# A change to a kernel

A Trainium2 kernel in raw Bass. Each change is traced through the code before it is run; then its result is given, and at the end why.

## The inputs

From the reference program:

~~~python
D_MODEL = 1024
BATCH = 1
SEQ = 1024
DEPTH = 1
A_HEADS = 4
A_QK_DIM = 64
A_WIDTH = A_HEADS * 2 * A_QK_DIM
Q_BLOCK = 128
N_BUCKETS = 32
MAX_DISTANCE = 128
B_HEADS = 4
B_HEAD_DIM = 64
B_WIDTH = B_HEADS * B_HEAD_DIM
B_DECAY_LORA = 64
B_AAA_LORA = 64
B_GATE_LORA = 128
B_LNX_EPS = 64e-5
C_GROUPS = 4
C_GROUP_DIM = 64
C_WIDTH = C_GROUPS * C_GROUP_DIM
CHUNK = 128
A_COLS = 3 * A_WIDTH
B_COLS = 3 * B_WIDTH + B_DECAY_LORA + B_AAA_LORA + B_GATE_LORA
C_COLS = 2 * C_WIDTH
IN_COLS = A_COLS + B_COLS + C_COLS
MIX_WIDTH = A_WIDTH + B_WIDTH + C_WIDTH
N_EXPERTS = 64
TOP_K = 8
N_GROUPS = 8
TOPK_GROUPS = 4
EXPERTS_PER_GROUP = N_EXPERTS // N_GROUPS
D_EXPERT = 256
D_SHARED = 256
ROUTED_SCALE = 2.5
EXPERT_BLOCK = 256
RMS_EPS = 1e-6
kernel_name = 'hybrid_diffattn_rwkv7_gmlp_moe_block'
~~~

The reference program's inputs, by name, type and shape:

~~~text
x: float32 [1, 1024, 1024]
c: float32 [1, 1024]
w_ada: float32 [1, 1024, 6144]
b_ada: float32 [1, 6144]
norm_pre_mix: float32 [1, 1024]
norm_post_mix: float32 [1, 1024]
norm_pre_ffn: float32 [1, 1024]
norm_post_ffn: float32 [1, 1024]
w_in: float32 [1, 1024, 3072]
w_out: float32 [1, 1024, 1024]
rel_bias_table: float32 [32, 4]
diff_lambda: float32 [1, 4, 64]
diff_subln: float32 [1, 128]
rwkv_mu: float32 [1, 1024]
rwkv_w0: float32 [1, 256]
rwkv_w2: float32 [1, 64, 256]
rwkv_a0: float32 [1, 256]
rwkv_a2: float32 [1, 64, 256]
rwkv_g2: float32 [1, 128, 256]
rwkv_k_k: float32 [1, 256]
rwkv_k_a: float32 [1, 256]
rwkv_r_k: float32 [1, 4, 64]
rwkv_lnx_g: float32 [1, 256]
rwkv_lnx_b: float32 [1, 256]
gmlp_ln_g: float32 [1, 256]
gmlp_ln_b: float32 [1, 256]
gmlp_w_s: float32 [1, 4, 128, 128]
gmlp_b_s: float32 [1, 4, 128]
router_w: float32 [1, 1024, 64]
router_bias: float32 [1, 64]
exp_w1: float32 [1, 64, 1024, 256]
exp_w3: float32 [1, 64, 1024, 256]
exp_w2: float32 [1, 64, 256, 1024]
shared_w1: float32 [1, 1024, 256]
shared_w3: float32 [1, 1024, 256]
shared_w2: float32 [1, 256, 1024]
~~~

## The kernel

This version passes the check below. Parts that the changes do not touch are left out, as marked.

~~~python
import concourse.bass as bass
from concourse import mybir
from contextlib import ExitStack
import math
import numpy as np
F32 = mybir.dt.float32
F32R = mybir.dt.float32r
ALU = mybir.AluOpType
ACT = mybir.ActivationFunctionType
AX = mybir.AxisListType
P = 128
D = 1024
S = 1024
NT = S // P
KC = D // P
BANK = 512
AH, AQK = 4, 64
# ... lines 18 to 22 left out
A_COLS, B_COLS = 3 * AW, 3 * BW + 64 + 64 + 128
# ... lines 24 to 31 left out
class Steps:
    def __init__(self, eng, sem):
        self.eng, self.sem, self.n = eng, sem, 0
# ... lines 35 to 38 left out
    def restart(self):
        self.eng.sem_inc(self.sem, 1)
        self.eng.sem_clear(self.sem)
        self.n = 0
def project(nc, io, dr, keep):
# ... lines 44 to 47 left out
    HALF = 2 * D
    GELU_AT = lambda t: 5 + 4 * t
    ADA_AT = [u for u in range(5, 6 * UNITS) if u % 5 in (0, 2, 4)][:2 * KC]
    with ExitStack() as ctx:
        sb = lambda n, s, dt=F32: ctx.enter_context(nc.sbuf_tensor(n, s, dt))
        spent = keep["spent"]
        def sem(n):
            spent.append(ctx.enter_context(nc.semaphore(n)))
            return spent[-1]
        hT = [sb(f"hT_{n}", [P, KC, S], F32R) for n in ("high", "low")]
        hT_at = (nc.sbuf_base + 31) // 32 * 32 - 2 * KC * S * 4
        w_at = hT_at + 2 * KC * S * 4
        w_raw = [sb(f"w_raw{j}", [P, KC, BANK]) for j in range(2)]
        w_high = [sb(f"w_in_high{j}", [P, KC, BANK], F32R) for j in range(2)]
        w_low = [nc.alloc_sbuf_tensor_at(f"w_in_low{j}", [P, KC, BANK], F32R, offset=w_at + j * KC * BANK * 4) for j in range(2)]
        acc = [sb(f"ada_sum{j}", [P, HALF]) for j in range(2)]
# ... lines 64 to 77 left out
        ada_first = [nc.alloc_sbuf_tensor_at(f"w_ada{n}", [P, HALF], F32, offset=hT_at + n * HALF * 4) for n in range(KC)]
# ... lines 79 to 83 left out
        table_b = nc.alloc_sbuf_tensor_at("table_b", [N_BUCKETS + 1, AH, P], F32, offset=BIAS_AT)
        oh = nc.alloc_sbuf_tensor_at("onehot", [N_BUCKETS + 1, 3 * P], F32, offset=flat_at)
        table = nc.alloc_sbuf_tensor_at("table", [N_BUCKETS + 1, AH], F32, offset=flat_at + 3 * P * 4)
        full = [acc[0][:, n * BANK:(n + 1) * BANK] for n in (2, 3, 0, 1)]
        h_bank = lambda b, k: bank[6 + k % 2] if b and k >= 4 else bank[4 + k % 4]
        bias_rows = acc[0][:, 0:AH * 3 * P].rearrange("p (h n) -> p h n", h=AH)
# ... lines 90 to 100 left out
        x_rstd, xn_ready, x_mm, hT_high, hT_low = sem("x_rstd"), [sem(f"xn_ready{b}") for b in range(2)], sem("x_mm"), sem("hT_high_done"), sem("hT_low_done")
# ... lines 102 to 116 left out
        def _(sp):
# ... lines 118 to 146 left out
            sp.wait_ge(x_mm, 2 * KC)
# ... lines 148 to 166 left out
            for h in range(AH):
                src = bass.AP(by_dist.tensor, h * P * 3 * P + P - 1, [[3 * P - 1, P], [1, 2 * P]])
# ... lines 169 to 175 left out
        def _(pool):
# ... lines 177 to 189 left out
            pool.wait_ge(x_mm, KC)
# ... lines 191 to 200 left out
        def _(act):
# ... lines 202 to 205 left out
            def split(g, i):
                act.wait_ge(w_in[g % 2][i], g // 2 * 16 + 16)
                act.copy(w_high[g % 2][:, pieces[i], :], w_raw[g % 2][:, pieces[i], :]).then_inc(high_done, 1)
            def x_squares(t):
                act.wait_ge(x_in[t], 16)
                step.then(act.activation(acc[1][:, 0:D], x[t], ACT.Square, accum_out=xs[:, 0, t:t + 1]))
# ... lines 212 to 223 left out
            for b in range(2):
                for k in range(KC):
                    if b == 0:
                        act.wait_ge(mod_ready, 1 + k // 4)
                    act.wait_ge(x_mm, b * KC + k + 1)
# ... lines 229 to 282 left out
        def _(dve):
# ... lines 284 to 297 left out
            def ada_add(part, k, src):
                a = acc[part % 2][:]
# ... lines 300 to 305 left out
            def ada_first_add(n, cs, k):
                a, src = acc[0][:, cs], ada_first[k][:, cs]
# ... lines 308 to 314 left out
            def low(g, i):
                dve.wait_ge(high_done, g * 4 + i + 1)
                tt(w_low[g % 2][:, pieces[i], :], w_raw[g % 2][:, pieces[i], :], w_high[g % 2][:, pieces[i], :], ALU.subtract).then_inc(low_done, 1)
# ... lines 318 to 434 left out
        def _(pe):
# ... lines 436 to 439 left out
            def first_column_sums(part, ps):
                for n in range((part.stop - part.start) // P):
                    at = part.start + n * P
                    q = mm(ps[:, n:n + 1], acc[0][:, at:at + P], one[:], start=True, stop=True)
                q.then_inc(ada_mm, 1)
            def column_sums(part, ps, at):
                pe.wait_ge(ada_sum, part * KC)
                for n in range(2 * KC):
                    q = mm(ps[:, at + n:at + n + 1], acc[part % 2][:, n * P:(n + 1) * P], one[:], start=True, stop=True)
                q.then_inc(ada_mm, 1)
            def transpose_x(b, k):
# ... lines 451 to 455 left out
                q.then_inc(x_mm, 1)
# ... lines 457 to 464 left out
            def unit_step(u, k):
                g, n = u // UNITS, u % UNITS
                w = (w_high[g % 2], w_low[g % 2])
# ... lines 468 to 509 left out
                    if t == 1:
                        pe.wait_ge(wsT_done, 1)
                    pe.wait_ge(v_ready, t)
                    if t > 1:
                        pe.wait_ge(yc_ready, t - 1)
                    for c in range(CG):
                        q = mm(ps_s[:, c * CD:(c + 1) * CD], w_sT[:, c, :], z[:, t - 1, CW + c * CD:CW + (c + 1) * CD], start=True, stop=True)
                    q.then_inc(sv_mm, 1)
                if u == 3 * UNITS - 1:
                    column_sums(1, ps_m, 0)
                if u == 5 * UNITS - 1:
                    column_sums(2, ps_m, 2 * KC)
                if u == 5 * UNITS + 3:
                    pe.wait_ge(mod_ready, 3)
                    pe.transpose(ps_m[0:4 * KC, P:2 * P], mod[:], ident[:]).then_inc(mod_T, 1)
                if 5 * UNITS <= u < 5 * UNITS + AH:
                    h = u - 5 * UNITS
                    if h == 0:
                        pe.wait_ge(table_done, 2)
                        pe.wait_ge(yc_ready, NT)
                    else:
                        pe.wait_ge(bias_rows_ready, h)
                    mm(ps_s[:, 0:3 * P], table_b[:, h, :], oh[:], start=True, stop=True).then_inc(bias_mm, 1)
def load_exp_and_ln(nc, act):
    act.add_instruction(mybir.InstLoadActFuncSet(act_func_set_id=EXP_AND_LN, name=nc.get_next_instruction_name(),
                                                 engine=mybir.EngineType.Activation))
def attend(nc, io, dr, keep):
    with ExitStack() as ctx:
        sb = lambda n, s: ctx.enter_context(nc.sbuf_tensor(n, s, F32))
        cleared, keep["spent"] = keep["spent"], []
        spent = keep["spent"]
        def sem(n):
            spent.append(ctx.enter_context(nc.semaphore(n)))
            return spent[-1]
        ident, qT, kT, v, bias = keep["ident"], keep["qT"], keep["kT"], keep["v"], keep["bias"]
        lp, lam = sb("lambda_par", [P, 4, AQK]), sb("lambda", [P, 4])
        gain = sb("subln", [P, 2 * AQK])
        p = [[sb(f"p{b}{m}", [P, (S, S // 2)[b]]) for m in range(2)] for b in range(2)]
        attn = [sb(f"attn{b}", [P, (S, S // 2)[b]]) for b in range(2)]
        aT = [sb(f"attnT{b}", [P, (NT, NT // 2)[b], P]) for b in range(2)]
# ... lines 550 to 555 stand in the diff
        ps_t, ps_o = (ctx.enter_context(nc.psum_tensor(n, [P, BANK], F32)) for n in ("ps_attnT", "ps_o"))
        consts_in, lam_dot, lam_exp, dve_step, act_step = (sem(n) for n in (
            "att_consts_in", "lam_dot", "lam_exp", "att_dve_step", "att_act_step"))
# ... lines 559 to 564 stand in the diff
        N = len(ITEMS)
        halves = lambda n: [(a, min(a + 4, n + 1)) for a in range(0, n + 1, 4)]
        halves_to = lambda i: sum(len(halves(n)) for _, n in ITEMS[:i])
        block = ctx.enter_context(nc.Block())
        @block.gpsimd
        def _(pool):
            for s in cleared:
                pool.sem_clear(s)
        @block.sync
        def _(sp):
            sp.dma_start(lp[:], io["diff_lambda"].rearrange("l a b -> l (a b)").partition_broadcast(P)).then_inc(consts_in, 16)
            sp.dma_start(gain[:], io["diff_subln"][0:1, :].partition_broadcast(P)).then_inc(consts_in, 16)
# ... lines 577 to 588 stand in the diff
            step = Steps(act, act_step)
            def exponentials(i):
                L = (ITEMS[i][1] + 1) * P
                act.wait_ge(s_max, i + 1)
                if i >= 2:
                    act.wait_ge(a_ready, i - 1)
                for m in range(2):
                    q = act.activation(p[i % 2][m][:, 0:L], ps_s[i % 2][:, m, 0:L], ACT.Exp, bias=st[i % 4][:, m:m + 1],
                                       accum_out=st[i % 4][:, 2 + m:3 + m])
                q.then_inc(s_exp, 1)
            def copy_half(i, x):
                a, z = halves(ITEMS[i][1])[x]
                act.wait_ge(t_mm, halves_to(i) + x + 1)
                if i >= 2:
                    act.wait_ge(o_mm, i - 1)
                act.copy(aT[i % 2][:, a:z, :], ps_t[:, 0:(z - a) * P].rearrange("p (a n) -> p a n", n=P)).then_inc(t_read, 1)
            def stats(i):
                s = st[i % 4]
                act.wait_ge(o_mm, i + 1)
                act.activation(s[:, 5:6], s[:, 2:3], ACT.Square, scale=math.sqrt(RMS_EPS))
                step.then(act.activation(junk[:], ps_o[:, 0:P], ACT.Square, accum_out=s[:, 8:9]))
                step.then(act.activation(s[:, 9:10], s[:, 8:9], ACT.Ln, scale=1.0 / P, bias=s[:, 5:6]))
                act.activation(s[:, 10:11], s[:, 9:10], ACT.Exp, scale=-0.5).then_inc(o_rstd, 1)
            for r in range(N + 3):
                if 2 <= r < N + 2:
                    copy_half(r - 2, 0)
                if r >= 3:
                    stats(r - 3)
                if 2 <= r < N + 2 and ITEMS[r - 2][1] >= 4:
                    copy_half(r - 2, 1)
                if r < N:
                    exponentials(r)
                if r == 0:
                    act.wait_ge(lam_dot, 1)
                    act.activation(lam[:, 2:4], lam[:, 0:2], ACT.Exp).then_inc(lam_exp, 1)
        @block.vector
# ... lines 625 to 630 stand in the diff
                h, n = ITEMS[i]
                L = (n + 1) * P
                w = min(L, 2 * P)
                dve.wait_ge(s_mm, i + 1)
                if i >= 4:
                    dve.wait_ge(o_ready, i - 3)
                near = ps_s[i % 2][:, :, L - w:L]
                step.then(tt(near, near, bias[:, h, 2 * P - w:2 * P].unsqueeze(1).to_broadcast([P, 2, w]), ALU.add))
                dve.tensor_reduce(st[i % 4][:, 0:2], ps_s[i % 2][:, :, 0:L], AX.X, ALU.max, negate=True).then_inc(s_max, 1)
            def lambdas():
                dve.wait_ge(consts_in, 32)
                step.then(tt(lp[:, 0, :], lp[:, 0, :], lp[:, 1, :], ALU.mult))
                step.then(tt(lp[:, 2, :], lp[:, 2, :], lp[:, 3, :], ALU.mult))
                step.then(dve.tensor_reduce(lam[:, 0:1], lp[:, 0, :], AX.X, ALU.add))
                dve.tensor_reduce(lam[:, 1:2], lp[:, 2, :], AX.X, ALU.add).then_inc(lam_dot, 1)
                step.then(ts(gain[:], gain[:], 1.0 - LAMBDA_INIT, None, ALU.mult))
                dve.wait_ge(lam_exp, 1)
                step.then(tt(lam[:, 0:1], lam[:, 3:4], lam[:, 2:3], ALU.subtract))
                step.then(ts(lam[:, 0:1], lam[:, 0:1], -LAMBDA_INIT, None, ALU.add))
            def combine(i):
                L, s, a = (ITEMS[i][1] + 1) * P, st[i % 4], attn[i % 2]
                dve.wait_ge(s_exp, i + 1)
                if i >= 2:
                    dve.wait_ge(t_mm, halves_to(i - 1))
                step.then(dve.reciprocal(s[:, 4:5], s[:, 3:4]))
                step.then(stt(s[:, 4:5], s[:, 2:3], lam[:, 0:1], s[:, 4:5], ALU.mult, ALU.mult))
                stt(a[:, 0:L], p[i % 2][1][:, 0:L], s[:, 4:5], p[i % 2][0][:, 0:L], ALU.mult, ALU.add).then_inc(a_ready, 1)
            def normed(i):
                dve.wait_ge(o_rstd, i + 1)
                if i >= 2:
                    dve.wait_ge(o_out[i % 2], 16 * (i // 2))
                stt(o[i % 2][:], ps_o[:, 0:P], st[i % 4][:, 10:11], gain[:], ALU.mult, ALU.mult).then_inc(o_ready, 1)
            for r in range(N + 3):
                if r < N:
                    row_max(r)
                if r == 0:
                    lambdas()
                if r >= 3:
                    normed(r - 3)
                if 1 <= r <= N:
# ... lines 671 to 712 left out
class Chunk:
    def __init__(self, sb, j):
# ... lines 715 to 725 left out
        self.ys, self.yq, self.yo = f("y", BW), f("y_sq", BW), f("y_out", BW)
# ... lines 727 to 737 left out
def rwkv(nc, io, dr, keep):
    HALF = math.exp(-0.5)
    with ExitStack() as ctx:
        sb = lambda n, s: ctx.enter_context(nc.sbuf_tensor(n, s, F32))
        cleared, keep["spent"] = keep["spent"], []
        spent = keep["spent"]
        def sem(n):
            spent.append(ctx.enter_context(nc.semaphore(n)))
            return spent[-1]
# ... lines 747 to 763 left out
        y_out = [sem(f"y_out{j}") for j in range(2)]
# ... lines 765 to 772 left out
        ta_mm, taT_ready, U_mm, U_ready, state_mm, state_ready, Y_mm, y_copy, y_var, y_rstd, y_ready = (sem(n) for n in (
            "ta_mm", "taT_ready", "U_mm", "U_ready", "state_mm", "state_ready", "Y_mm", "y_copy", "y_var", "y_rstd", "y_ready"))
# ... lines 775 to 791 left out
        at_mm = lambda c, k, e: (c * 7 + k) * 2 + e + 1
# ... lines 793 to 799 left out
        def _(sp):
            sp.wait_ge(keep["rwkv_in"], 16 * 14)
            sp.sem_inc(ready, 1)
            def store(c):
                sp.wait_ge(y_ready, c + 1)
                sp.dma_start(dr["ymix"][c * P:(c + 1) * P, AW:AW + BW], chunk[c % 2].yo[:]).then_inc(y_out[c % 2], 16)
# ... lines 806 to 808 left out
            for t in range(2):
                sp.wait_ge(y_out[t], 16)
# ... lines 811 to 814 left out
            for j in range(2):
                sp.wait_ge(y_out[j], 16 * NT // 2)
        @block.gpsimd
        def _(pool):
# ... lines 819 to 832 left out
            def bonus_value(c):
                w = chunk[c % 2]
                pool.wait_ge(bonus, c + 1)
                if c >= 2:
                    pool.wait_ge(y_ready, c - 1)
# ... lines 838 to 849 left out
        def _(act):
# ... lines 851 to 856 left out
            def copy_pow(c, k, e):
                dst = (pow2, pow4, pow8, None, pow2, pow4)[k]
                act.wait_ge(inv_mm, at_mm(c, k, e))
# ... lines 860 to 887 left out
            def copy_y(c):
                act.wait_ge(Y_mm, c + 1)
                if c >= 2:
                    act.wait_ge(y_ready, c - 1)
# ... lines 892 to 921 left out
            def copy_gate(c):
                act.wait_ge(lora_mm, c + 1)
                if c >= 6:
                    act.wait_ge(y_ready, c - 5)
# ... lines 926 to 989 left out
        def _(dve):
# ... lines 991 to 998 left out
            dve.sem_inc(state_ready, 1)
            dve.wait_ge(ready, 1)
            def add(c, k, e):
                w = chunk[c % 2]
                dst, src = (w.inv[:, heads(e), :], sums(e)) if k < 4 else (rhs_half(w, e), rhs_sums(e))
                dve.wait_ge(inv_mm, at_mm(c, k, e))
# ... lines 1005 to 1100 left out
            def y_final(c):
# ... lines 1102 to 1106 left out
                if c >= 2:
                    dve.wait_ge(y_out[c % 2], c // 2 * 16)
                tt(w.yo[:], w.ys[:], w.vb[:], ALU.add).then_inc(y_ready, 1)
# ... lines 1110 to 1385 left out
BLOCKS = E + (S * TOP_K - E) // P
# ... lines 1387 to 1392 left out
LISTS = S // P
# ... lines 1394 to 1411 left out
def norm_route_experts(nc, io, dr, keep, out):
    with ExitStack() as ctx:
        ends = {}
        def sb(n, s, dt=F32):
            made = ctx.enter_context(nc.sbuf_tensor(n, s, dt))
            ends[n] = nc.sbuf_base
            return made
        sem = lambda n: ctx.enter_context(nc.semaphore(n))
# ... lines 1420 to 1426 left out
        slot1_at = keep["parts_at"] + KC * D * 4
        post, scale, shift = (nc.alloc_sbuf_tensor_at(n, [P, D], F32, offset=slot1_at + j * D * 4) for j, n in enumerate(("post_scale", "scale2", "shift2")))
        e_bias = sb("router_bias", [P, E])
        ones, strict, before = sb("ones", [P, P]), sb("strict", [P, P]), sb("group_before", [P, NG, NG])
# ... lines 1431 to 1438 left out
        part = lambda n, s, offset: nc.alloc_sbuf_tensor_at(n, s, F32R, offset=offset)
        row_at = lambda n: ends[n] - D * 4
        w_out_s = [part("w_out_high", [P, KC, D], keep["parts_at"]), part("w_out_low", [P, KC, D], W_OUT_AT)]
# ... lines 1442 to 1446 left out
        cnt, more, nblk, end, ind, nbc = sb("counts", [E, 1]), sb("more", [E, 8]), sb("n_blocks", [E, 1]), sb("end", [E, 1]), sb("ended", [E, NB]), sb("nbc", [E, P])
# ... lines 1448 to 1450 left out
        consts_in, weights_in, zero_done, zero_out, dve_step, act_step = (sem(n) for n in (
# ... lines 1452 to 1456 left out
        half_mm, yT_mm, proj_mm, up_mm, hT_mm, pos_mm, route_mm, aT_mm, down_mm = (sem(n) for n in (
# ... lines 1458 to 1479 left out
        def _(sp):
# ... lines 1481 to 1497 left out
            sp.wait_ge(zero_done, 1)
            sp.dma_start(dr["h2"][S:S + P, 0:D], lane[0].ysh[:]).then_inc(zero_out, 16)
            sp.dma_start(dr["h2"][S:S + P, D:], lane[0].ysh[:, 0:E]).then_inc(zero_out, 16)
            sp.dma_start(dr["acc"][S:S + P, :], lane[0].ysh[:]).then_inc(zero_out, 16)
            sp.dma_start(dr["lists"], io["c_lists"]).then_inc(lists_in, 16)
            for r in range(-1, NT + 2):
# ... lines 1504 to 1525 left out
                if r >= 2:
                    t = r - 2
                    sp.wait_ge(ysh_done, 2 * t + 2)
                    sp.dma_start(dr["acc"][rows(t), :], lane[t % 2].ysh[:]).then_inc(acc_out[t % 2], 16)
            for landed in (*x2_out, *h2_out):
                sp.wait_ge(landed, nth(NT))
            sp.wait_ge(zero_out, 48)
# ... lines 1533 to 1536 left out
        def _(pool):
# ... lines 1538 to 1542 left out
            for t in range(NT):
                w = lane[t % 2]
                pool.wait_ge(pos_done, t + 1)
                for n in range(TOP_K):
                    pool.indirect_dma_start(flat, bass.IndirectOffsetOnAxis(ap=w.dest[:, n:n + 1], axis=0), ids[:, t:t + 1], None).then_inc(lists_out[t % 2], 16)
# ... lines 1548 to 1552 left out
            pool.indirect_dma_start(list_rows[:], None, dr["lists"], bass.IndirectOffsetOnAxis(ap=row[:], axis=0)).then_inc(rows_in, 16)
# ... lines 1554 to 1559 left out
            for n in range(4):
                pool.wait_ge(idx_ready, n + 1)
                pool.indirect_dma_start(keep["xg"][n][:], None, dr["h2"], bass.IndirectOffsetOnAxis(ap=idx[n][:], axis=0),
                                         bounds_check=S - 1, oob_is_err=False).then_inc(xg_in[n], 16)
            stage["gpsimd"](pool)
        @block.scalar
        def _(act):
# ... lines 1567 to 1591 left out
            def h_copy(t):
                w = lane[t % 2]
                act.wait_ge(hT_mm, t + 1)
                if t >= 2:
                    act.wait_ge(up_mm, t - 1)
# ... lines 1597 to 1611 left out
            def shared_out(t):
                w = lane[t % 2]
                if t == 0:
                    act.wait_ge(zero_out, 48)
# ... lines 1616 to 1620 left out
            def split_first():
                act.wait_ge(w13_in[0], 64)
                for which, k in PIECES:
                    act.copy(stage["w13_s"][0][0][:, which, k], stage["w13"][:, 0, which, k]).then_inc(stage["w_high"], 1)
# ... lines 1625 to 1670 left out
        def _(dve):
            step = Steps(dve, dve_step)
            tt, ts, stt = dve.tensor_tensor, dve.tensor_scalar, dve.scalar_tensor_tensor
            dve.memset(lane[0].ysh[:], 0.0).then_inc(zero_done, 1)
# ... lines 1675 to 1711 left out
            def shared_arg(t):
                w = lane[t % 2]
                dve.wait_ge(up_mm, t + 1)
# ... lines 1715 to 1808 left out
            def split_first(pieces):
                for n in pieces:
                    which, k = PIECES[n]
                    dve.wait_ge(stage["w_high"], n + 1)
                    tt(stage["w13_s"][0][1][:, which, k], stage["w13"][:, 0, which, k], stage["w13_s"][0][0][:, which, k],
                       ALU.subtract).then_inc(stage["w_low"], 1)
# ... lines 1815 to 1891 left out
        def _(pe):
# ... lines 1893 to 1936 left out
            def up(t, steps):
# ... lines 1938 to 1950 left out
                if steps[-1] == KC - 1:
                    q.then_inc(up_mm, 1)
# ... lines 1953 to 2038 left out
            pe.wait_ge(rows_in, 16)
            pe.transpose(ps_c[:, 0:P], list_rows[:], ident[:]).then_inc(rows_T, 1)
            stage["tensor"](pe)
def experts(nc, io, dr, keep, out, ctx):
    I32 = mybir.dt.int32
    DE = D + E
    sem = lambda n: ctx.enter_context(nc.semaphore(n))
    ident, tab, lists, tab_done, x2_out = keep["ident"], keep["tab"], keep["list_ids"], keep["tab_done"], keep["x2_out"]
    raw = keep["w_experts"]
    w13 = raw[:, :, 0:2 * KC * F].rearrange("p s (a k f) -> p s a k f", a=2, k=KC)
    w2 = raw[:, :, 2 * KC * F:].rearrange("p s (k d) -> p s k d", k=FC)
    def at(n, s, offset, dt=F32):
        return nc.alloc_sbuf_tensor_at(n, s, dt, offset=offset)
    idx, xg, acc_out = keep["idx"], keep["xg"], keep["acc_out"]
    row = DE * 4
    xg01, xg23 = XG_AT[0], XG_AT[2]
    w2_low = at("w2_low", [P, 2, BANK], xg01 + 2 * row, F32R)
    w2_high = [at(f"w2_high{n}", [P, BANK], xg01 + 2 * row + (2 + n) * BANK * 4, F32R) for n in range(2)]
    sg = at("act", [P, F], xg01 + 2 * row + 4 * BANK * 4)
    y1_at = xg01 + 2 * row + 4 * BANK * 4 + F * 4
    half1 = y1_at + 2 * D * 4
    small = xg23 + 2 * row + 5 * D * 4
    xT = [at("xT_high", [P, KC, P], y1_at + D * 4, F32R), at("xT_low", [P, KC, P], small - D * 4, F32R)]
    w13_s = [[at(f"w13_{n}0", [P, 2, KC, F], W_OUT_AT + j * 4 * D * 4, F32R) for j, n in enumerate(("high", "low"))],
             [at("w13_high1", [P, 2, KC, F], half1, F32R), at("w13_low1", [P, 2, KC, F], xg23 + 2 * row, F32R)]]
    y = [at("y_rows0", [P, D], half1 + 4 * D * 4), at("y_rows1", [P, D], y1_at)]
    assert half1 + 5 * D * 4 <= xg23
    aT_s = [at("actT_high", [P, P], W_OUT_AT + 8 * D * 4, F32R), at("actT_low", [P, P], small, F32R)]
    wslot = [at(f"slot_w{j}", [P, 1], small + P * 4 + j * 32) for j in range(4)]
    sidx = [at(f"scatter_idx{j}", [P, 1], small + P * 4 + (4 + j) * 32, I32) for j in range(4)]
    assert small + P * 4 + 8 * 32 <= W_OUT_AT and W_OUT_AT + 8 * D * 4 + P * 4 <= 224 * 1024
    aT = keep["upper"]
    w2_s = [[w2_high[n][:], w2_low[:, n]] for n in range(2)]
    PASSES = ((0, 0), (0, 1), (1, 0))
    PIECES = [(which, slice(half * KC // 2, (half + 1) * KC // 2)) for which in range(2) for half in range(2)]
    bank = keep["rbank"]
    ps_x, ps_y, ps_h, ps_a = bank[0:2], bank[2:4], bank[4], bank[5:5 + FC]
    held = sem("held")
    w13_in, w2_in = keep["w13_in"], keep["w2_in"]
    w13_ready, w2_ready, dve_step = sem("w13_ready"), sem("w2_ready"), sem("e_dve_step")
# ... lines 2079 to 2094 stand in the diff
    def entry(eng, which, n, hi):
        return eng.value_load(tab[0:1, which, bass.ds(n, 1)], min_val=0, max_val=hi)
    def sync(sp):
        def load(e, s, turn, after):
            if after is not None:
                sp.wait_ge(w_low, sp.value_load(tab[0:1, 3, bass.ds(after, 1)], min_val=4, max_val=4 * BLOCKS))
            if after is not None or s >= PREFETCHED:
                load_up(sp, io, keep, e, s)
            if after is not None or s:
                before = (s - 1) % SLOTS
                sp.wait_ge(w2_in[before], turn * 32 + (32 if s else 0))
                sp.sem_inc(w2_ready, 1)
            if after is not None:
                sp.wait_ge(dn_mm, sp.value_load(tab[0:1, 2, bass.ds(after, 1)], min_val=1, max_val=BLOCKS) + 1)
            if after is not None or s >= PREFETCHED:
                load_down(sp, io, keep, e, s)
            sp.wait_ge(w13_in[s], turn * 64 + 64)
            sp.sem_inc(w13_ready, 1)
        for s in range(SLOTS):
            load(s, s, 0, None)
        sp.wait_ge(tab_done, 1)
        with sp.Fori(1, E // SLOTS) as i:
            for s in range(SLOTS):
                load(i * SLOTS + s, s, i, i * SLOTS + s - SLOTS)
        sp.wait_ge(w2_in[SLOTS - 1], E // SLOTS * 32)
        sp.sem_inc(w2_ready, 1)
        for half in range(2):
            sp.wait_ge(w_low, sp.value_load(tab[0:1, 3, E - SLOTS + 1 + half:E - SLOTS + 2 + half], min_val=4, max_val=4 * BLOCKS))
            for t in range(4 * half, 4 * half + 4):
# ... lines 2124 to 2132 stand in the diff
        sp.wait_ge(outs, 16 * NT)
# ... lines 2134 to 2140 stand in the diff
            pool.indirect_dma_start(xg[j][:], None, dr["h2"], bass.IndirectOffsetOnAxis(ap=idx[j][:], axis=0),
                                     bounds_check=S - 1, oob_is_err=False).then_inc(xg_in[j], 16)
        for j in range(2):
            pool.wait_ge(acc_out[j], 8 * NT)
        with pool.Fori(0, TURNS) as i:
            with pool.If(nb > i * 4):
                for j in range(4):
                    b = i * 4 + j
# ... lines 2149 to 2161 stand in the diff
        act.sem_inc(y_ready, 1)
        def x_copy(n):
            act.wait_ge(x_mm, n + 1)
            act.copy(xT[0][:, 0:4, :], ps_x[0][:].rearrange("p (k n) -> p k n", k=4))
            act.copy(xT[0][:, 4:8, :], ps_x[1][:].rearrange("p (k n) -> p k n", k=4)).then_inc(x_copied, 1)
        def split(n, par, pieces):
            e, w = entry(act, 0, n, E - 1), entry(act, 1, n, SLOTS - 1)
            act.wait_ge(w13_ready, e + 1)
            for which, k in pieces:
                act.copy(w13_s[par][0][:, which, k], w13[:, bass.ds(w, 1), which, k].squeeze(1)).then_inc(w_high, 1)
        def down_operands(n):
            act.wait_ge(at_mm, n + 1)
            act.copy(aT_s[0][:], ps_a[1][:, 0:P]).then_inc(aT_high, 1)
            e, w = entry(act, 0, n, E - 1), entry(act, 1, n, SLOTS - 1)
            act.wait_ge(w2_ready, e + 1)
            for half in range(2):
                act.copy(w2_s[half][0], w2[:, bass.ds(w, 1), 1, half * BANK:(half + 1) * BANK].squeeze(1)).then_inc(d_high, 1)
        def silu(n):
            act.wait_ge(up_mm, n + 1)
            act.activation(sg[:], ps_h[:, 0:F], ACT.Silu).then_inc(silu_done, 1)
        x_copy(0)
        act.wait_ge(x2_out[1], 8 * NT)
        split(1, 1, PIECES)
        act.wait_ge(acc_out[0], 8 * NT)
        silu(0)
        x_copy(1)
        split(2, 0, PIECES[:2])
        act.wait_ge(acc_out[1], 8 * NT)
        with act.Fori(0, TURNS) as i:
            with act.If(nb > i * 4):
                for j in range(4):
                    b = i * 4 + j
                    down_operands(b)
                    split(b + 2, j % 2, PIECES[2:])
                    act.wait_ge(act_ready, b + 1)
                    silu(b + 1)
                    x_copy(b + 2)
                    split(b + 3, (j + 1) % 2, PIECES[:2])
                    act.wait_ge(y_free, b + 3)
                    act.wait_ge(dn_mm, b + 2)
                    act.copy(y[j % 2][:, 0:BANK], ps_y[0][:])
                    act.copy(y[j % 2][:, BANK:], ps_y[1][:]).then_inc(y_ready, 1)
        load_exp_and_ln(nc, act)
# ... lines 2205 to 2211 stand in the diff
    def vector(dve):
        step = Steps(dve, dve_step)
        dve.wait_ge(tab_done, 1)
        nb = n_blocks(dve)
        def index(n, j):
            dve.tensor_copy(idx[j][:], lists[:, bass.ds(n, 1)]).then_inc(idx_ready, 1)
        def split_rest(n, par, pieces):
            w = entry(dve, 1, n, SLOTS - 1)
            for m in pieces:
                which, k = PIECES[m]
                dve.wait_ge(w_high, n * 4 + m + 1)
                dve.tensor_tensor(w13_s[par][1][:, which, k], w13[:, bass.ds(w, 1), which, k].squeeze(1),
                                  w13_s[par][0][:, which, k], ALU.subtract).then_inc(w_low, 1)
        def down_rest(n):
            w = entry(dve, 1, n, SLOTS - 1)
            dve.wait_ge(aT_high, n + 1)
            dve.tensor_tensor(aT_s[1][:], ps_a[1][:, 0:P], aT_s[0][:], ALU.subtract).then_inc(aT_ready, 1)
            for half in range(2):
                dve.wait_ge(d_high, n * 2 + half + 1)
                dve.tensor_tensor(w2_s[half][1], w2[:, bass.ds(w, 1), 1, half * BANK:(half + 1) * BANK].squeeze(1), w2_s[half][0],
                                  ALU.subtract).then_inc(d_low, 1)
        def x_rest(n, j):
            dve.wait_ge(x_copied, n + 1)
            dve.tensor_tensor(xT[1][:, 0:4, :], ps_x[0][:].rearrange("p (k n) -> p k n", k=4), xT[0][:, 0:4, :], ALU.subtract)
            dve.tensor_tensor(xT[1][:, 4:8, :], ps_x[1][:].rearrange("p (k n) -> p k n", k=4), xT[0][:, 4:8, :], ALU.subtract).then_inc(x_low, 1)
            dve.tensor_copy(wslot[j][:], xg[j][:, bass.ds(entry(dve, 0, n, E - 1) + D, 1)]).then_inc(xw_ready, 1)
        def activate(n, j):
            dve.wait_ge(silu_done, n + 1)
            dve.wait_ge(xw_ready, n + 1)
            dve.scalar_tensor_tensor(sg[:], sg[:], wslot[j][:], ps_h[:, F:2 * F], ALU.mult, ALU.mult).then_inc(act_ready, 1)
        x_rest(0, 0)
        split_rest(1, 1, (0, 1, 2, 3))
        activate(0, 0)
        x_rest(1, 1)
        with dve.Fori(0, TURNS) as i:
            with dve.If(nb > i * 4):
                for j in range(4):
                    b = i * 4 + j
                    dve.wait_ge(at_mm, b + 1)
                    dve.wait_ge(dn_mm, b + 1)
                    dve.tensor_copy(aT[:], ps_a[0][:, 0:P])
                    dve.wait_ge(y_free, b + 1)
                    dve.wait_ge(idx_ready, b + 1)
                    step.then(dve.tensor_copy(sidx[j][:], idx[j][:]))
                    index(b + 4, j)
                    split_rest(b + 2, j % 2, (0, 1))
                    down_rest(b)
                    split_rest(b + 2, j % 2, (2, 3))
                    activate(b + 1, (j + 1) % 4)
                    x_rest(b + 2, (j + 2) % 4)
                step.restart()
        dve.wait_ge(y_ready, (nb + 3) // 4 * 4 + 1)
# ... lines 2264 to 2269 stand in the diff
            if t + 1 < NT:
                times_post(t + 1)
            dve.wait_ge(keep["x2_in"][t // 4], 64)
            dve.wait_ge(posted, t + 1)
            dve.wait_ge(f_rstd, t + 1)
            dve.scalar_tensor_tensor(x2[t], acc_post[t][:], f_st[:, t, 2:3], x2[t], ALU.mult, ALU.add).then_inc(sums, 1)
    def tensor(pe):
        pe.wait_ge(tab_done, 1)
        nb = n_blocks(pe)
        pe.sem_inc(dn_mm, 1)
        def x_transpose(n, j, turn):
            pe.wait_ge(xg_in[j], turn * 16 + 16)
            for k in range(KC):
                q = pe.transpose(ps_x[k // 4][:, (k % 4) * P:(k % 4 + 1) * P], xg[j][:, 0:D].rearrange("p (c k) -> p k c", k=KC)[:, k, :], ident[:])
            q.then_inc(x_mm, 1)
        def up(n, par):
            pe.wait_ge(w_low, n * 4 + 4)
            pe.wait_ge(x_low, n + 1)
            for k in range(KC):
                for m, (a, z) in enumerate(PASSES):
                    q = pe.matmul(ps_h[:].rearrange("p (a n) -> p a n", a=2), xT[a][:, k, :], w13_s[par][z][:, :, k, :],
                                  start=(k == 0 and m == 0), stop=(k == KC - 1 and m == 2))
            q.then_inc(up_mm, 1)
        x_transpose(0, 0, 0)
        up(0, 0)
        x_transpose(1, 1, 0)
        with pe.Fori(0, TURNS) as i:
            with pe.If(nb > i * 4):
                for j in range(4):
                    b = i * 4 + j
                    pe.wait_ge(act_ready, b + 1)
                    for k in range(FC):
                        q = pe.transpose(ps_a[k][:, 0:P], sg[:].rearrange("p (c k) -> p k c", k=FC)[:, k, :], ident[:])
                    q.then_inc(at_mm, 1)
                    up(b + 1, (j + 1) % 2)
                    x_transpose(b + 2, (j + 2) % 4, i + (j + 2) // 4)
                    e, w = entry(pe, 0, b, E - 1), entry(pe, 1, b, SLOTS - 1)
                    pe.wait_ge(w2_ready, e + 1)
                    pe.wait_ge(aT_ready, b + 1)
                    pe.wait_ge(y_ready, b + 1)
                    for n in range(2):
                        pe.matmul(ps_y[n][:], aT[:], w2[:, bass.ds(w, 1), 0, n * BANK:(n + 1) * BANK].squeeze(1), start=True, stop=False)
# ... lines 2312 to 2315 left out
                    q.then_inc(dn_mm, 1)
    return {"sync": sync, "gpsimd": gpsimd, "scalar": scalar, "vector": vector, "tensor": tensor,
            "w13_s": w13_s, "w13": w13, "w_high": w_high, "w_low": w_low}
def load_up(eng, io, keep, e, s):
    w13 = keep["w_experts"][:, s, 0:2 * KC * F].rearrange("p (a k f) -> p a k f", a=2, k=KC)
    for which, name in enumerate(("exp_w1", "exp_w3")):
        view = io[name][0].rearrange("e (p k) f -> e p k f", p=P)[bass.ds(e, 1)].squeeze(0)
# ... lines 2323 to 2325 left out
def load_down(eng, io, keep, e, s):
    w2 = keep["w_experts"][:, s, 2 * KC * F:].rearrange("p (k d) -> p k d", k=FC)
    view = io["exp_w2"][0].rearrange("e (p k) d -> e p k d", p=P)[bass.ds(e, 1)].squeeze(0)
# ... lines 2329 to 2335 left out
def constants():
# ... lines 2337 to 2346 left out
    return {
# ... lines 2348 to 2356 left out
        "c_thresholds": f(np.broadcast_to([-1] + [P * n for n in range(1, S // P)], (E, 8))),
# ... lines 2358 to 2362 left out
        "c_empty": f(S + np.arange(P)[:, None]),
        "c_lists": f(np.broadcast_to(S + np.arange(P)[None, :], (E * LISTS + 1, P))),
        "c_list_at": f(np.arange(E)[None, :] * S + 1),
        "c_halves": f(-math.exp(-0.5) * np.concatenate([s < SUB, s >= SUB], 1)),
    }
def build(nc, io, out, dr):
    with ExitStack() as ctx:
        sb = lambda n, s: ctx.enter_context(nc.sbuf_tensor(n, s, F32))
        keep = {"spent": [], "ident": sb("ident", [P, P]), "upper": sb("upper", [P, P]), "eps": sb("eps", [P, 4])}
        with ExitStack() as qkv:
            for n, s in (("qT", [P, AH, S]), ("kT", [P, AH, S]), ("v", [P, NT, AW])):
                keep[n] = qkv.enter_context(nc.sbuf_tensor(n, s, F32))
            keep["bias"] = nc.alloc_sbuf_tensor_at("bias", [P, AH, 2 * P], F32, offset=BIAS_AT)
# ... lines 2376 to 2378 left out
            for n, s in (("wa0", [P, 2 * BW]), ("k_k", [P, BW]), ("k_a", [P, BW]), ("r_k", [P, BW]), ("lnx_g", [P, BW]),
                         ("lnx_b", [P, BW]), ("wa2", [P, 2 * BW]), ("g2", [P, BW]), ("mask4", [P, 4, SUB]), ("masks", [P, 4, SUB]), ("cum_m", [P, P]),
                         ("halves_m", [P, 2])):
                keep["rwkv"][n] = nc.alloc_sbuf_tensor_at(n, s, F32, offset=at)
                at += 4 * math.prod(s[1:])
            keep["mixed"] = [nc.alloc_sbuf_tensor_at(f"p_mixed{j}", [P, B_COLS], F32, offset=MIXED_AT + j * B_COLS * 4) for j in range(NT)]
# ... lines 2385 to 2388 left out
        keep["ym_in"] = [ctx.enter_context(nc.semaphore(f"ymix_in{j}")) for j in range(2)]
        keep["ymix_first"] = [nc.alloc_sbuf_tensor_at(f"ymix_first{j}", [P, D], F32, offset=YMIX_AT + j * D * 4) for j in range(2)]
        keep["idx_ready"] = ctx.enter_context(nc.semaphore("idx_ready"))
        keep["idx"] = [ctx.enter_context(nc.sbuf_tensor(f"idx{j}", [P, 1], mybir.dt.int32)) for j in range(4)]
        keep["xg_in"], keep["acc_out"] = ([ctx.enter_context(nc.semaphore(f"{n}{j}")) for j in range(m)] for n, m in (("xg_in", 4), ("acc_out", 2)))
        keep["xg"] = [nc.alloc_sbuf_tensor_at(f"gathered{j}", [P, D + E], F32, offset=XG_AT[j]) for j in range(4)]
        for n in ("w13_in", "w2_in"):
            keep[n] = [ctx.enter_context(nc.semaphore(f"{n}{s}")) for s in range(SLOTS)]
        keep["w_out"] = nc.alloc_sbuf_tensor_at("w_out", [P, KC, D], F32, offset=W_OUT_AT)
        rwkv(nc, io, dr, keep)
        keep["post_in"], keep["x2_in"] = ctx.enter_context(nc.semaphore("post_in")), [ctx.enter_context(nc.semaphore(f"x2_kept_in{n}")) for n in range(2)]
        slots_at = (nc.sbuf_base + 31) // 32 * 32
        keep["w_experts"] = nc.alloc_sbuf_tensor_at("w_experts", [P, SLOTS, 3 * KC * F], F32, offset=slots_at)
        keep["parts_at"] = slots_at
        assert slots_at + SLOTS * 3 * KC * F * 4 <= XG_AT[0]
        keep["post2"] = nc.alloc_sbuf_tensor_at("post2", [P, D], F32, offset=slots_at + (3 * KC + 2 * KC) * F * 4)
        keep["x2"] = [nc.alloc_sbuf_tensor_at(f"x2_kept{half}", [P, 4, D], F32, offset=slots_at + (1 + half) * 3 * KC * F * 4) for half in range(2)]
        keep["acc_at"] = [slots_at + n * D * 4 for n in (0, 1, 2, 3, 4, 5, 11, 16, 17)]
        with nc.sbuf_tensor("w_prefetched", [P, PREFETCHED, 3 * KC * F], F32):
            norm_route_experts(nc, io, dr, keep, out)
DUMP = ["rows", "mixed", "ymix", "x2", "h2", "acc", "out_x"]
_INS = ['x', 'c', 'w_ada', 'b_ada', 'norm_pre_mix', 'norm_post_mix', 'norm_pre_ffn', 'norm_post_ffn',
        'w_in', 'w_out', 'rel_bias_table', 'diff_lambda', 'diff_subln', 'rwkv_mu', 'rwkv_w0', 'rwkv_w2', 'rwkv_a0', 'rwkv_a2',
        'rwkv_g2', 'rwkv_k_k', 'rwkv_k_a', 'rwkv_r_k', 'rwkv_lnx_g', 'rwkv_lnx_b', 'gmlp_ln_g', 'gmlp_ln_b', 'gmlp_w_s', 'gmlp_b_s',
        'router_w', 'router_bias', 'exp_w1', 'exp_w3', 'exp_w2', 'shared_w1', 'shared_w3', 'shared_w2']
def kernel(**inputs):
    import concourse.bacc as bacc
    from concourse.bass_utils import run_bass_kernel_spmd
    nc = bacc.Bacc("TRN2", target_bir_lowering=False, num_devices=1)
    arrays, io = {}, {}
    for name, a in [(n, np.ascontiguousarray(inputs[n])) for n in _INS] + list(constants().items()):
        arrays[f"in_{name}"] = a
        io[name] = nc.dram_tensor(f"in_{name}", a.shape, mybir.dt.from_np(a.dtype), kind="ExternalInput").ap()
    out = nc.dram_tensor("out_x", (1, S, D), F32, kind="ExternalOutput").ap()
    dr = {
        "rows": nc.dram_tensor("rows", (1, 6 * D), F32).ap(),
        "mixed": nc.dram_tensor("mixed", (S, B_COLS), F32).ap(),
        "bias_by_dist": nc.dram_tensor("bias_by_dist", (AH, P, 3 * P), F32).ap(),
        "x2": nc.dram_tensor("x2", (S, D), F32).ap(),
# ... lines 2428 to 2433 stand in the diff
    r = run_bass_kernel_spmd(nc, [arrays], core_ids=[0])
    return r.results[0]["out_x"]
~~~

## The check

Each version is built for the chip and then run in the instruction-level simulator with its race detector on. The run must end, and the outputs must be finite and agree with the reference within bounds. A version can fail by a data race, a semaphore race, a deadlock, NaN or inf, wrong values, a read of memory that it has not written, or a refusal by the build. The simulator fills memory that was never written with NaN and refuses most reads of bytes that still belong to an earlier tile.

## Change 1, to the kernel above

~~~diff
--- before.py
+++ after.py
@@ -550,6 +550,7 @@
         o = [sb(f"o{b}", [P, P]) for b in range(2)]
         junk = sb("squares", [P, P])
         st = [sb(f"soft_stats{b}", [P, 12]) for b in range(4)]
+        zero = sb("zero_rows", [P, D])
         ps_long = ctx.enter_context(nc.psum_tensor("ps_long", [P, 2, S], F32))
         ps_short = ctx.enter_context(nc.psum_tensor("ps_short", [P, 2, S // 2], F32))
         ps_s = (ps_long, ps_short)
@@ -559,6 +560,7 @@
         s_mm, s_max, s_exp, a_ready, t_mm, t_read, o_mm, o_rstd, o_ready = (sem(n) for n in (
             "scores_mm", "scores_max", "scores_exp", "attn_ready", "attnT_mm", "attnT_copied", "o_mm", "o_rstd", "o_ready"))
         o_out, mixed_in = [sem(f"o_out{b}") for b in range(2)], sem("mixed_in")
+        zero_done, zero_out = sem("att_zero_done"), sem("att_zero_out")
         mixed = keep["mixed"]
         assert nc.sbuf_base <= MIXED_AT
         ITEMS = [(h, n) for h in range(AH) for a in range(NT // 2) for n in (NT - 1 - a, a)]
@@ -577,12 +579,16 @@
             rwkv_constants(nc, io, dr, keep, sp)
             for c in range(NT):
                 sp.dma_start(mixed[c][:], dr["mixed"][c * P:(c + 1) * P, :]).then_inc(mixed_in, 16)
+            sp.wait_ge(zero_done, 1)
+            for t in range(NT):
+                sp.dma_start(dr["acc1"][t * P:(t + 1) * P, :], zero[:]).then_inc(zero_out, 16)
             for i, (h, n) in enumerate(ITEMS):
                 sp.wait_ge(o_ready, i + 1)
                 sp.dma_start(dr["ymix"][n * P:(n + 1) * P, h * P:(h + 1) * P], o[i % 2][:]).then_inc(o_out[i % 2], 16)
             for b in range(2):
                 sp.wait_ge(o_out[b], 16 * (N // 2))
             sp.wait_ge(mixed_in, 16 * NT)
+            sp.wait_ge(zero_out, 16 * NT)
         @block.scalar
         def _(act):
             load_exp_and_ln(nc, act)
@@ -625,6 +631,7 @@
         def _(dve):
             step = Steps(dve, dve_step)
             tt, ts, stt = dve.tensor_tensor, dve.tensor_scalar, dve.scalar_tensor_tensor
+            dve.memset(zero[:], 0.0).then_inc(zero_done, 1)
             dve.memset(keep["rwkv"]["wa2"][64:128, BW:], 0.0)
             dve.memset(keep["rwkv"]["wa2"][0:64, 0:BW], 0.0)
             def row_max(i):
@@ -2079,16 +2086,21 @@
     w_high, w_low, x_low = sem("w_high"), sem("w_low"), sem("x_low")
     aT_high, d_high, d_low = sem("aT_high"), sem("w2_high"), sem("w2_low")
     xg_in, idx_ready = keep["xg_in"], keep["idx_ready"]
-    x_mm, x_copied, xw_ready, up_mm, silu_done, act_ready, at_mm, aT_ready, dn_mm, y_ready, y_out, y_free = (
+    x_mm, x_copied, xw_ready, up_mm, silu_done, act_ready, at_mm, aT_ready, dn_mm, y_ready, y_free = (
         sem(n) for n in ("x_mm", "x_copied", "xw_ready", "up_mm", "silu_done", "act_ready",
-                         "at_mm", "aT_ready", "dn_mm", "y_ready", "e_y_out", "e_y_free"))
+                         "at_mm", "aT_ready", "dn_mm", "y_ready", "e_y_free"))
+    y_out, sums_of = [sem(f"e_y_out{j}") for j in range(2)], [dr["acc"], dr["acc1"]]
     TURNS = (BLOCKS + 3) // 4
+    slots_at = keep["parts_at"]
     post, x2 = keep["post2"], [keep["x2"][t // 4][:, t % 4, :] for t in range(NT)]
     acc_tile = [nc.alloc_sbuf_tensor_at(f"acc_tile{t}", [P, D], F32, offset=keep["acc_at"][t]) for t in range(NT)]
     acc_post = [nc.alloc_sbuf_tensor_at(f"acc_post{t}", [P, D], F32, offset=W_OUT_AT + t * D * 4) for t in range(NT)]
     squares = [nc.alloc_sbuf_tensor_at(f"acc_squares{n}", [P, D], F32, offset=half1 + n * D * 4) for n in range(2)]
+    acc1_at = [slots_at + n * D * 4 for n in (18, 19, 20, 21, 22, 23)] + [half1 + n * D * 4 for n in (2, 3)]
+    acc1_tile = [nc.alloc_sbuf_tensor_at(f"acc1_tile{t}", [P, D], F32, offset=acc1_at[t]) for t in range(NT)]
     f_st = nc.alloc_sbuf_tensor_at("f_stats", [P, NT, 3], F32, offset=keep["acc_at"][NT])
-    f_step, acc_in = sem("f_act_step"), [sem(f"acc_in{t}") for t in range(NT)]
+    f_step, acc_in, acc1_in = sem("f_act_step"), [sem(f"acc_in{t}") for t in range(NT)], [sem(f"acc1_in{t}") for t in range(NT)]
+    f_added, f_held = sem("f_added"), sem("f_held")
     f_rstd, posted, sums, outs = sem("f_rstd"), sem("f_posted"), sem("f_sums"), sem("f_out")
     def n_blocks(eng):
         return eng.value_load(tab[0:1, 2, E - 1:E], min_val=E, max_val=BLOCKS)
@@ -2124,9 +2136,19 @@
                 sp.dma_start(keep["x2"][half][:, t % 4, :], dr["x2"][t * P:(t + 1) * P, :]).then_inc(keep["x2_in"][half], 16)
         sp.wait_ge(dn_mm, sp.value_load(tab[0:1, 2, E - SLOTS + 1:E - SLOTS + 2], min_val=1, max_val=BLOCKS) + 1)
         sp.dma_start(keep["post2"][:], dr["rows"][:, 5 * D:6 * D].partition_broadcast(P)).then_inc(keep["post_in"], 16)
-        sp.wait_ge(y_out, n_blocks(sp) * 16)
+        nb = n_blocks(sp)
+        sp.wait_ge(y_out[1], nb // 2 * 16)
         for t in range(NT):
-            sp.dma_start(acc_tile[t][:], dr["acc"][t * P:(t + 1) * P, :]).then_inc(acc_in[t], 16)
+            sp.dma_start(acc_tile[t][:], dr["acc1"][t * P:(t + 1) * P, :]).then_inc(acc_in[t], 16)
+        sp.wait_ge(y_out[0], (nb + 1) // 2 * 16)
+        sp.sem_inc(f_held, 1)
+        sp.wait_ge(w_high, (nb + 3) // 4 * 16 + 10)
+        sp.sem_inc(f_held, 1)
+        sp.wait_ge(w_low, (nb + 3) // 4 * 16 + 8)
+        sp.sem_inc(f_held, 1)
+        sp.wait_ge(dn_mm, (nb + 3) // 4 * 4 + 1)
+        for t in range(NT):
+            sp.dma_start(acc1_tile[t][:], dr["acc"][t * P:(t + 1) * P, :]).then_inc(acc1_in[t], 16)
         for t in range(NT):
             sp.wait_ge(sums, t + 1)
             sp.dma_start(out[0][t * P:(t + 1) * P, :], x2[t]).then_inc(outs, 16)
@@ -2134,7 +2156,7 @@
     def gpsimd(pool):
         pool.wait_ge(tab_done, 1)
         nb = n_blocks(pool)
-        pool.sem_inc(y_free, 3)
+        pool.sem_inc(y_free, 2)
         def gather(n, j):
             pool.wait_ge(idx_ready, n + 1)
             pool.sem_inc(held, 1)
@@ -2149,13 +2171,14 @@
                     pool.wait_ge(x_mm, b + 1)
                     pool.wait_ge(xw_ready, b + 1)
                     gather(b + 4, j)
+                    pool.wait_ge(y_out[j % 2], (i * 2 + j // 2) * 16)
+                    pool.sem_inc(y_free, 1)
                     pool.wait_ge(y_ready, b + 2)
                     pool.sem_inc(held, 1)
-                    pool.wait_ge(y_out, b * 16)
-                    pool.sem_inc(y_free, 1)
-                    pool.indirect_dma_start(dr["acc"], bass.IndirectOffsetOnAxis(ap=sidx[j][:], axis=0), y[j % 2][:], None,
-                                            bounds_check=S - 1, oob_is_err=False, compute_op=ALU.add).then_inc(y_out, 16)
-        pool.wait_ge(y_out, (nb + 3) // 4 * 64)
+                    pool.indirect_dma_start(sums_of[j % 2], bass.IndirectOffsetOnAxis(ap=sidx[j][:], axis=0), y[j % 2][:], None,
+                                            bounds_check=S - 1, oob_is_err=False, compute_op=ALU.add).then_inc(y_out[j % 2], 16)
+        for j in range(2):
+            pool.wait_ge(y_out[j], (nb + 3) // 4 * 32)
     def scalar(act):
         act.wait_ge(tab_done, 1)
         nb = n_blocks(act)
@@ -2205,7 +2228,7 @@
         f_after = Steps(act, f_step)
         act.wait_ge(w_low, (nb + 3) // 4 * 16 + 8)
         for t in range(NT):
-            act.wait_ge(acc_in[t], 16)
+            act.wait_ge(f_added, t + 1)
             f_after.then(act.activation(squares[t % 2][:], acc_tile[t][:], ACT.Square, accum_out=f_st[:, t, 0:1]))
             f_after.then(act.activation(f_st[:, t, 1:2], f_st[:, t, 0:1], ACT.Ln, scale=1.0 / D, bias=keep["eps"][:, 0:1]))
             act.activation(f_st[:, t, 2:3], f_st[:, t, 1:2], ACT.Exp, scale=-0.5).then_inc(f_rstd, 1)
@@ -2264,6 +2287,9 @@
         dve.wait_ge(keep["post_in"], 16)
         def times_post(t):
             dve.wait_ge(acc_in[t], 16)
+            dve.wait_ge(acc1_in[t], 16)
+            dve.tensor_tensor(acc_tile[t][:], acc_tile[t][:], acc1_tile[t][:], ALU.add).then_inc(f_added, 1)
+            dve.wait_ge(f_added, t + 1)
             dve.tensor_tensor(acc_post[t][:], acc_tile[t][:], post[:], ALU.mult).then_inc(posted, 1)
         times_post(0)
         for t in range(NT):
@@ -2428,6 +2454,7 @@
         "h2": nc.dram_tensor("h2", (S + P, D + E), F32).ap(),
         "lists": nc.dram_tensor("lists", (E * LISTS + 1, P), F32).ap(),
         "acc": nc.dram_tensor("acc", (S + P, D), F32).ap(),
+        "acc1": nc.dram_tensor("acc1", (S + P, D), F32).ap(),
         "ymix": nc.dram_tensor("ymix", (S, D), F32).ap(),
     }
     build(nc, io, out, dr)
~~~

### Trace

1. Hunks in order.
- attend: new SBUF tile `zero_rows` [P, D], 4 KiB per partition; new semaphores `att_zero_done`, `att_zero_out`.
- attend sync: eight stores of `zero` into `dr["acc1"]`, then a tail wait of 16*NT.
- attend vector: a memset of `zero`.
- experts: `y_out` becomes two semaphores; `sums_of`, eight `acc1_tile`, eight `acc1_in`, `f_added` and `f_held` are new.
- experts sync tail: reads acc1 into `acc_tile`, then acc into `acc1_tile`, with new waits.
- gpsimd: the first `y_free` is 2 instead of 3, the `y_out` wait moves ahead of `y_ready`, and scatters alternate between two targets.
- scalar waits `f_added`; vector adds the two tiles in place. DRAM `acc1` is declared (S+P, D).

2. Zeroing. DVE: `dve.memset(zero[:], 0.0).then_inc(zero_done, 1)`. SP: `sp.wait_ge(zero_done, 1)`, then eight stores cover rows 0..1023. The tail waits 128 = 16*8 before the block ends, so `zero` is not reused while a store reads it, and acc1 is whole before rwkv and experts. Both semaphores are made by `sem`, so they enter `spent` and rwkv's pool clears them. SP waits only on a memset that waits on nothing, so no cycle forms.

3. Does the tile fit? The printed tiles: ident, upper, eps 1056 bytes; qT, kT, v 49152; lambda and gain 1568; p 12288; attn 6144; aT 6144; o, junk, stats 1792; new 4096: about 82 KB. `assert nc.sbuf_base <= MIXED_AT` bounds it, but the value of MIXED_AT, of BIAS_AT and the start of the rwkv constants are left out. This stays a small residual risk.

4. Rows S.. of acc1 are never written. Empty entries carry indices S+p; the scatter has `bounds_check=S-1, oob_is_err=False`, so those rows are dropped, and the final reads take rows below S only. No unwritten bytes reach a tile.

5. Pool loop by hand. At b = 4i+j the wait is `(i * 2 + j // 2) * 16`. For b=0 and b=1: 0. For b=2 and b=3: 16, meaning scatters 0 and 1 respectively. For b=21 (i=5, j=1): 160, the ten odd blocks 1..19. So every earlier scatter of that parity has landed. The Trainium skill warns that an accumulating DMA beside another access to the same bytes loses additions; here one scatter per target is in flight, and the concurrent one goes to the other DRAM tensor.

6. Is `y[j % 2]` free when ACT writes it? ACT for b waits `y_free` b+3. Initial 2 plus one per pool trip gives b+3 exactly after trip b's increment, which follows the landing of scatter b-2, the last reader of the same half. For b=2: 5 is reached in trip 2 after y_out[0] = 16. Closed.

7. `sidx[j]`: DVE for b waits `y_free` b+1, so b-1 increments, through pool trip b-2, whose wait covers scatter b-4, the last reader of that slot. For b=0 and 1 the initial 2 is enough. For b=4: 5 needs trip 2, which waited for scatter 0. The lower start does not open this slot.

8. Could the moved increment lock? ACT b needs pool trip b up to `y_free`. That needs x_mm b+1, xw_ready b+1 and idx_ready b+5. `index(b + 4, j)` comes early in DVE trip b, after at_mm b+1, dn_mm b+1 and y_free b+1; PE's at_mm b+1 needs act_ready b+1 from DVE's previous trip; dn_mm b+1 is block b-1. None needs ACT's y copy for b. The old scatters complete on their own. Pool then waits y_ready b+2, which follows that copy. There is no cycle.

9. Scatter data: pool issues b after y_ready b+2, from ACT after dn_mm b+2, and PE needed aT_ready b+1, which DVE raises after the completed sidx copy. Both operands are ready.

10. SP counts. nb runs 64..127. Odd blocks below nb: nb//2; even ones: (nb+1)//2. For nb=101: 50 and 51. Block 101 and later padding blocks carry only dropped rows. The waits `y_out[1]` at 800 and `y_out[0]` at 816 then cover all real additions. Since increments of a parity are serialized by pool, no later DMA can fill an earlier count. The pool tail: two of each parity per turn, 32 each. Correct.

11. Are `acc_tile` destinations free with only the odd wait? A slot is 24 KiB, six units of D*4. Units 0..5 are slot 0, 11 slot 1, 16 slot 2. SLOTS divides 64, has slots past 2, and 4 is what fits. With nb odd, block nb-1 belongs to expert 63 in slot 3, since each expert has a block. Scatter nb-2 landed, so dn_mm for nb-2 happened and expert 62's weights are read. With nb even, nb-1 itself landed. The table's padding entries are built in left-out lines; the same units were already loaded before padding work ended.

12. `acc1_tile` 0..5 take units 18..23, slot 3, which padding work may still read. Totals: w_high 4+4+2 up front and 16 per turn, matching +10; w_low 4+4, matching +8; dn_mm 1+4 per turn, matching `(nb + 3) // 4 * 4 + 1`. All splits, their remainders and down matmuls are over. The ACT copies of w2 precede the last `w_high`, and DVE's `down_rest` precedes the last `w_low`. The loads of slot 3 were waited by w13_in and w2_in.

13. Tiles 6 and 7 lie at half1+2 and +3 units, inside `w13_high1` (four units). Its last PE reader is up(4T-1), before the last dn_mm in PE order, and matmuls complete in order. ACT's last write there is covered by w_high. `squares` take units 0 and 1, y_rows0 unit 4. Nothing overlaps.

14. Tail. DVE waits acc_in and acc1_in for t, adds in place, increments `f_added`, waits t+1, then multiplies by post. ACT reads acc_tile only after f_added t+1. Two SBUF fp32 inputs from partition 0 are legal. Both readers only read afterwards. DVE needs post_in, whose DMA is issued before the new SP waits; SP's waits need only loops for which SP has already made every load and increment. No lock.

15. Semaphores grow by eleven in experts and two in attend; the full total is not printable.

16. Weighing: no fault is found. The riskiest new access is the load of `acc1_tile` over slot 3 and w13_high1, closed by `sp.wait_ge(dn_mm, (nb + 3) // 4 * 4 + 1)` together with the w_high and w_low totals. The remaining doubt is the attend space and unseen table padding. The forecast is a pass.

Verdict before the run: it passes the check (chance of passing: 84 in 100).

### Result

The version passed the check. It also gave the right result on a Trainium2 chip.

## Why change 1 passed

A near version failed with a data race:

~~~text
RaceCondition: Single-core race (core 0)
WRITE(acc1_tile0_8037) without proper synchronization with prior op READ(w_experts_7983) which is Activation instruction #2010, but this WRITE is only synchronized with Activation instructions through #2006. The current op is SDMA packets on HWDGE queue of SP (qSPDynamicHW) engines 0,1,2,3,4,5,6,7,8,9,10,11,12,13,14,15 (#630 on engine 0).
Prior Instruction I-9919 : ACT TensorCopy out=[dt.float32r@w13_high0_8003_set:[[4096, 128], [1, 1024]]] in=[dt.float32@w_experts_7983_set:R[Activation_tmp_9924][[24576, 128], [1, 1024]]]  update:S[w_high]++1
[cut]
~~~

From that version to this one:

~~~diff
--- before.py
+++ after.py
@@ -2101,5 +2101,5 @@
     f_st = nc.alloc_sbuf_tensor_at("f_stats", [P, NT, 3], F32, offset=keep["acc_at"][NT])
     f_step, acc_in, acc1_in = sem("f_act_step"), [sem(f"acc_in{t}") for t in range(NT)], [sem(f"acc1_in{t}") for t in range(NT)]
-    f_added = sem("f_added")
+    f_added, f_held = sem("f_added"), sem("f_held")
     f_rstd, posted, sums, outs = sem("f_rstd"), sem("f_posted"), sem("f_sums"), sem("f_out")
     def n_blocks(eng):
@@ -2142,5 +2142,9 @@
             sp.dma_start(acc_tile[t][:], dr["acc1"][t * P:(t + 1) * P, :]).then_inc(acc_in[t], 16)
         sp.wait_ge(y_out[0], (nb + 1) // 2 * 16)
+        sp.sem_inc(f_held, 1)
+        sp.wait_ge(w_high, (nb + 3) // 4 * 16 + 10)
+        sp.sem_inc(f_held, 1)
         sp.wait_ge(w_low, (nb + 3) // 4 * 16 + 8)
+        sp.sem_inc(f_held, 1)
         sp.wait_ge(dn_mm, (nb + 3) // 4 * 4 + 1)
         for t in range(NT):
~~~

The most fragile place is the reuse of expert slot 3. `acc1_at` puts six of the new tiles at units 18 to 23 from `slots_at`. A slot is `3 * KC * F * 4` = 24576 bytes, or six units, so these units are slot 3. Blocks past `nb` still read weights until the last turn ends.

The two split totals differ. ACT raises `w_high` 4+4+2 times before its loop and 16 times per turn. DVE raises `w_low` 4+4 times and 16 per turn. ACT's last `split(b + 3, (j + 1) % 2, PIECES[:2])` therefore makes two copies that no `w_low` increment follows, and `dn_mm` does not depend on them either. When `nb` is not a multiple of 4, only `sp.wait_ge(w_high, (nb + 3) // 4 * 16 + 10)` covers them.

The near version has the `w_low` and `dn_mm` waits but not this one. The message names that gap: WRITE of `acc1_tile0` against I-9919, an ACT copy from `w_experts` into `w13_high0` that increments `w_high`. At j=3 the last split has parity 0, which fits. The load was ordered only through ACT #2006, while the read is #2010.

The deciding rule, that a DMA must be ordered after the completion of the engine's read that it overwrites (here through ACT #2010, not only #2006), comes from the message and the code. What the `f_held` increments add is not isolated by any run; no printed line waits on `f_held`.

The trace in hindsight. The forecast was right. Step 12 decided it: it recounted `w_high` as 10 plus 16 per turn and `w_low` as 8 plus 16, and named both waits. It did not say that the last two ACT copies are exactly what `w_low` misses. The pass settles, for the checker, the attend space left open in step 3. It also settles the padding-table doubt of step 11 for the inputs run; both rested on left-out lines. The message's partition stride of 24576 elements is four slots of 6144, which confirms the inferred slot count of 4.

To carry over. When a DMA reuses a buffer after a software-pipelined loop, count each reader's own completions to the end. A downstream semaphore can miss the copies that run ahead for a block whose remaining pieces never come.
